# A change to a kernel

A Trainium2 kernel in Tile. Each change is traced through the code before it is run; then its result is given, and at the end why.

## The inputs

From the reference program:

~~~python
D_MODEL = 1024
BATCH = 1
SEQ = 512
DEPTH = 1
GRID_W = 64
CTX_LEN = 256
N_Q_HEADS = 8
N_KV_HEADS = 2
HEAD_DIM = 64
GROUP = N_Q_HEADS // N_KV_HEADS
ATTN_DIM = N_Q_HEADS * HEAD_DIM
KV_DIM = N_KV_HEADS * HEAD_DIM
CONV_DIM = D_MODEL - ATTN_DIM
MIX_DIM = ATTN_DIM + CONV_DIM
CONV_K = 3
OFF_K = ATTN_DIM
OFF_V = OFF_K + KV_DIM
OFF_B = OFF_V + KV_DIM
OFF_C = OFF_B + CONV_DIM
OFF_U = OFF_C + CONV_DIM
MIX_IN_DIM = OFF_U + CONV_DIM
D_FF = 2816
N_MOD = 9
ROPE_THETA = 10000.0
Q_BLOCK = 128
ATTN_SCALE = HEAD_DIM ** -0.5
EPS = 1e-6
D_MIX = D_MODEL
RET_HEADS = 4
RET_WIDTH = D_MIX // 2
RET_DK = RET_WIDTH // RET_HEADS
RET_DV = RET_WIDTH // RET_HEADS
GLA_HEADS = 4
GLA_WIDTH = D_MIX - RET_WIDTH
GLA_DV = GLA_WIDTH // GLA_HEADS
GLA_DK = GLA_DV // 2
GLA_RANK = 16
GLA_GATE_NORM = 16.0
CHUNK = 64
ROPE_BASE = 10000.0
N_KEYS = 128
N_EXPERTS = N_KEYS * N_KEYS
PEER_HEADS = 8
PEER_TOPK = 16
PEER_DQ = 256
PEER_BLOCK = 128
N_MOD_2 = 6
IN_COLS = sum(IN_SIZES)
def setup_inputs(seed=0):
    out = dict(first_inputs(seed))
    for name, value in second_inputs(seed + 1).items():
        if name != "x":
            out[name + "_2"] = value
    return out
def setup_inputs(seed=0):
    import zlib
    import numpy as np
    out = dict(_drawn_inputs(seed))
    spreads = {}
    factors = {'norm_ffn1': 4.836,
     'q_norm': 8.0,
     'k_norm': 8.0,
     'attn_out_norm': 3.888,
     'conv_out_norm': 3.896,
     'norm_ffn2': 5.283,
     'norm1_w_2': 5.11,
     'norm2_w_2': 4.561,
     'gla_gk_bias_f_2': 7.121,
     'gla_gk_bias_b_2': 7.716,
     'norm_f_w_2': 2.837}
    for name, (base, spread) in spreads.items():
        noise = np.random.default_rng([zlib.crc32(name.encode()), seed]).standard_normal(out[name].shape)
        drawn = base * np.exp(spread * noise) if base else spread * noise
        out[name] = __import__('jax').numpy.asarray(drawn.astype(out[name].dtype))
    for name, factor in factors.items():
        out[name] = (out[name] * factor).astype(out[name].dtype)
    return out
~~~

## The kernel

This version passes the check below. Parts that the changes do not touch are left out, as marked.

~~~python
from contextlib import ExitStack
import numpy as np
import concourse.bass as bass
import concourse.tile as tile
from concourse import mybir
F32 = mybir.dt.float32
F16 = mybir.dt.float16
U32 = mybir.dt.uint32
I32 = mybir.dt.int32
AF = mybir.ActivationFunctionType
ALU = mybir.AluOpType
AX = mybir.AxisListType.X
MUL, ADD, SUB = ALU.mult, ALU.add, ALU.subtract
P = 128
D = 1024
KT = 8
T = 512
NT = 4
TC = 256
# ... lines 20 to 23 left out
WS = 64.0
AS = 0.125
US = 4.0
# ... lines 27 to 34 stand in the diff
    j = np.arange(P)[:, None]
    i = np.arange(P)[None, :]
    f = np.float32
# ... lines 38 to 51 left out
    row, col = (t // 64).astype(f), (t % 64).astype(f)
# ... lines 53 to 66 left out
class Rot:
    def __init__(self, items):
        self.items, self.i = items, 0
    def __call__(self):
        r = self.items[self.i % len(self.items)]
        self.i += 1
        return r
# ... lines 74 to 81 left out
    def f(self, *shape, at=0):
        n = int(np.prod(shape))
        assert at + n <= self.n
        return shp(self.ap[:, at:at + n], shape)
    def h(self, *shape, at=0):
        n = int(np.prod(shape))
        assert at % 2 == 0 and n % 2 == 0 and at + n <= 2 * self.n
        return shp(self.ap[:, at // 2:(at + n) // 2].bitcast(F16), shape)
# ... lines 90 to 93 left out
def build(tc, A, cst, coff, out, stop=None, dbg=None):
# ... lines 95 to 98 left out
    psp = es.enter_context(tc.tile_pool(name="psp", bufs=1, space=bass.MemoryType.PSUM))
    drp = es.enter_context(tc.tile_pool(name="drp", bufs=1, space=bass.MemoryType.DRAM))
    es.enter_context(tc.manual_schedule())
    es.enter_context(nc.allow_non_contiguous_dma(reason="strided weight tiles"))
    V, S, G, PE, SP = nc.vector, nc.scalar, nc.gpsimd, nc.tensor, nc.sync
    arena = sb.tile([P, NARENA], F32, name="arena")
    holes = [(0, NARENA)]
    def al(n, top=False):
        n = -(-n // 8) * 8
        for i in (range(len(holes) - 1, -1, -1) if top else range(len(holes))):
            o, m = holes[i]
            if m >= n:
                if top:
                    holes[i] = (o, m - n)
                    b = Buf(arena[:, o + m - n:o + m], o + m - n, n)
                else:
                    holes[i] = (o + n, m - n)
                    b = Buf(arena[:, o:o + n], o, n)
                if holes[i][1] == 0:
                    holes.pop(i)
                return b
        raise MemoryError(f"arena: {n} wanted, {holes}")
    def fr(*bs):
        for b in bs:
            holes.append((b.off, b.n))
        holes.sort()
        i = 0
        while i + 1 < len(holes):
            if holes[i][0] + holes[i][1] == holes[i + 1][0]:
                holes[i] = (holes[i][0], holes[i][1] + holes[i + 1][1])
                holes.pop(i + 1)
            else:
                i += 1
    def room(n):
        return any(m >= n for _, m in holes)
    banks = [psp.tile([P, 512], F32, name=f"bank{i}") for i in range(8)]
    def checkpoint(name, ap):
        if dbg is not None and name in dbg:
            n = ap.shape[1:]
            o = dbg[name][:ap.shape[0], :int(np.prod(n))]
            if len(n) > 1:
                o = shp(o, tuple(n))
            G.dma_start(o, ap)
        if stop == name:
            raise Stop
    def mm(o, l, r, start=True, stop=True):
        PE.matmul(o, l, r, start=start, stop=stop)
    def tr(o, i):
        PE.transpose(o, i, (ident if i.dtype == F32 else ident16)[:i.shape[0], :i.shape[0]])
    def mm3(o, ws, xs, first=True, last=True):
        n = len(ws)
        for k in range(n):
            (wh, wl), (xh, xl) = ws[k], xs[k]
            mm(o, wh, xh, first and k == 0, False)
            mm(o, wh, xl, False, False)
            mm(o, wl, xh, False, last and k == n - 1)
    def act(o, i, f=AF.Copy, **kw):
        S.activation(o, i, f, **kw)
# ... lines 157 to 163 left out
    def stt(o, a, s, b, op0, op1):
        V.scalar_tensor_tensor(o, a, s, b, op0=op0, op1=op1)
    def tt(o, a, b, op, e=None):
        (e or V).tensor_tensor(o, a, b, op=op)
    def tsc(o, a, s, op, s2=None, op2=None, e=None):
        if op2 is None:
            (e or V).tensor_scalar(o, a, s, None, op0=op)
        else:
            (e or V).tensor_scalar(o, a, s, s2, op0=op, op1=op2)
    W4 = {k: v[0] for k, v in A.items() if len(v.shape) == 4}
    W = {k: (v[0] if len(v.shape) == 3 and v.shape[0] == 1 else v) for k, v in A.items()}
    def cdma(o, key, eng=None):
        a, n = coff[key]
        (eng or S).dma_start(o, cst[:, a:a + n])
    NSTG, NSPL = 2, 5
    stg_free = [al(2048) for _ in range(NSTG)]
    raw_free = []
    spl_free = [al(2048) for _ in range(NSPL)]
    q_load, q_raw, q_split = [], [], []
    staged, ready = {}, {}
    def pump_load():
        while q_load and stg_free:
            key, fn = q_load.pop(0)
            staged[key] = stg_free.pop(0)
            fn(staged[key])
            q_split.append(key)
    def pump_raw():
        while q_raw and raw_free:
            key, fn = q_raw.pop(0)
# ... lines 193 to 212 stand in the diff
            before = len(ready)
            pump_split(1)
            assert len(ready) > before, (key, q_split[:3], len(spl_free), len(stg_free), list(staged))
        return ready[key]
# ... lines 217 to 222 left out
    def done(key):
        spl_free.append(ready.pop(key))
    def ring(lst, n, size=2048):
        while len(lst) > n:
            fr(lst.pop())
        while len(lst) < n:
            lst.append(al(size))
    def wload(key, w, r0, nk, c0, ncol, scale=WS):
        src = w[r0:r0 + nk * P, c0:c0 + ncol].rearrange("(k p) c -> p k c", p=P)
        info[key] = (nk * ncol, scale)
        q_load.append((key, lambda b: SP.dma_start(b.f(nk, ncol), src)))
    def rload(key, eng):
        kind, c, h = key
        src = W["w_ada" if kind == "ada" else "w_mod_2"][512 * h:512 * h + 512, 512 * c:512 * c + 512]
        q_raw.append((key, lambda b: eng.dma_start(b.f(4, 512), src.rearrange("(k p) c -> p k c", p=P))))
    def wk(b, nk, ncol, c0, n=P):
        h, l = b.h(nk, ncol), b.h(nk, ncol, at=2048)
        return [(h[:, k, c0:c0 + n], l[:, k, c0:c0 + n]) for k in range(nk)]
    small = lambda n: al(n).f(n)
    ident, ones, iota = small(P), small(P), small(P)
    ident16 = al(64).h(P)
    vec, mods, mods2, sc, eps, mcol = small(256), small(144), small(96), small(32), small(8)[:, 0:1], small(64)
    rst = al(768).f(768)
    tmpb = [al(512) for _ in range(3)]
    tmps = [b.f(512) for b in tmpb]
    tmp = Rot(tmps)
    m3 = mods.rearrange("p (n j) -> p n j", j=2)
    m23 = mods2.rearrange("p (n j) -> p n j", j=2)
    mcv = mcol.rearrange("p (a k) -> p a k", k=8)
# ... lines 252 to 255 left out
    def vrow(t, name, ap, n):
        S.dma_start(rows[t][r[t]:r[t] + n, :], ap)
        vi[name] = 128 * t + r[t]
        r[t] += n
    r8 = lambda ap: ap.rearrange("(r p) -> r p", p=P)
# ... lines 261 to 274 left out
    for ch in range(11):
# ... lines 276 to 288 left out
    vrow(1, "b_mod", r8b(A["b_mod_2"]), 48)
    vrow(1, "final_norm", r8(A["final_norm"]), 8)
    vrow(1, "norm1", r8b(A["norm1_w_2"]), 8)
# ... lines 292 to 297 stand in the diff
    V.memset(eps, EPS)
    V.tensor_copy(ident16, ident)
    for t in range(2):
        tr(banks[t][:, 0:P], rows[t])
        V.tensor_copy(vec[:, P * t:P * t + P], banks[t][:, 0:P])
    col = lambda name, n=0: vec[:, vi[name] + n:vi[name] + n + 1]
# ... lines 304 to 306 left out
    XA, XB, XC = slice(0, 256), slice(256, 512), slice(512, 768)
    def ssq(r_, src, first):
        if first:
            act(r_, src, AF.Square)
        else:
            t = tmp()[:, :src.shape[-1]]
            act(t, src, AF.Square)
            tt(r_, r_, t, ADD)
    def rstd(r_, n, bank):
        b = bank[:, :r_.shape[-1]]
        mm(b, ones, r_)
        act(r_, b, AF.Sqrt, bias=eps, scale=1.0 / n)
        V.reciprocal(r_, r_)
    def split(src, hi, lo, add=0.0):
        if isinstance(add, float):
            act(hi, src)
            tt(lo, src, hi, SUB)
        else:
            act(hi, src, AF.Identity, bias=add)
            stt(lo, src, add, hi, ADD, SUB)
# ... lines 327 to 329 left out
        late = None
# ... lines 331 to 341 left out
        for _ in modnorm_g(*args):
# ... lines 343 to 345 left out
    def step(g, n=1):
        for _ in range(n):
            if next(g, 1):
                return
    def drain(g):
        for _ in g:
            pass
# ... lines 353 to 358 left out
    def hpair(b, n):
        return b.h(KT, n), b.h(KT, n, at=KT * n)
    hk = lambda h, cs=slice(None): [(h[0][:, k, cs], h[1][:, k, cs]) for k in range(h[0].shape[1])]
    b_x, b_c = al(4096), al(2048)
    xT, cT = b_x.f(KT, T), b_c.f(KT, TC)
    bk = Rot(banks)
    def to_features(tok, dst, bk=bk):
# ... lines 366 to 371 left out
    for hh, cs in ((0, XA), (1, XB)):
# ... lines 373 to 384 left out
        kind, c, h = key
# ... lines 386 to 398 left out
        m, bias = mods_of(kind)
# ... lines 400 to 416 left out
        b, b2 = banks[2 * n], banks[2 * n + 1]
# ... lines 418 to 441 left out
    for key in items[:36]:
# ... lines 443 to 445 left out
    b_h, b_hc = al(4096), al(2048)
    hx, hc = hpair(b_h, T), hpair(b_hc, TC)
    coef(0, "norm_ffn1", m3, 1, 0)
    coef(1, "norm_ffn1", m3, 1, 1)
    for cs in (XA, XB):
        drain(modnorm_x(cs, 0, m3, 0, 0))
# ... lines 452 to 469 left out
        for ch in range(11):
# ... lines 471 to 501 left out
    def ffn_out(tag, acts, ctx, gx, gc, hook, post, more=None, stat=None):
# ... lines 503 to 531 left out
        for i, cs in enumerate(([XC] if ctx else []) + [XA, XB]):
# ... lines 533 to 543 left out
        fr(*acts)
    acts = ffn("f1", True, mhook)
    coef(0, "norm_mix", m3, 4, 0)
# ... lines 547 to 554 stand in the diff
    for n in range(8):
        for hh in range(2):
            wload(("f2o", n, hh), W["w_ffn2_out"], 11 * P * hh, 11, P * n, P)
    for ch in (2, 3, 4, 5, 0, 1, 6, 7, "lr", 9, 8, 10, 11, 12, 13):
# ... lines 559 to 564 left out
    def mix_norm(cs):
# ... lines 566 to 569 left out
        else:
            drain(modnorm_x(cs, 0, m3, 3, 0))
# ... lines 572 to 589 left out
    IW = 1.0 / WS
    ring(spl_free, len(spl_free) + 2)
    fr(b_c)
    b_h2 = al(4096)
    h2 = hpair(b_h2, T)
# ... lines 595 to 602 stand in the diff
    cdma(b_rp.f(128, at=128), "sin1", SP)
# ... lines 604 to 617 stand in the diff
        mm3(b[:, 0:256], tok(hc, a), mixw[2])
        act(b_kc.f(2, 128)[:, a], b[:, 0:128], scale=IW)
        put_v(a, b[:, 128:256])
    rstd(rst[:, XB], D, banks[7])
    mix_norm(XB)
    for ch in range(2):
# ... lines 624 to 736 stand in the diff
        q = qT[:, h, P * a:P * a + P]
        n, s_ = nm(), spair()
        for j in range(2):
# ... lines 740 to 749 left out
    def ptrans(a, h, p):
        pt = ptr_().h(6, 2, P)
        for j in range(2):
# ... lines 753 to 755 left out
            src = b[:, 0:384].rearrange("p (s t) -> p s t", s=3)
            hi = pt[:, 3 * j:3 * j + 3, 0]
# ... lines 758 to 760 left out
    def pv(a, h, pt):
        o = obk[:, 64 * h:64 * h + 64]
        g = h // 4
        for st in range(6):
            mm(o, pt[:, st, 0], vv[:, st, g, 0], st == 0, False)
            mm(o, pt[:, st, 0], vv[:, st, g, 1], False, False)
            mm(o, pt[:, st, 1], vv[:, st, g, 0], False, st == 5)
        if h == 7:
# ... lines 769 to 836 stand in the diff
    ring(raw_free, 2)
    for key in items:
        rload(key, G)
    pump_raw()
    b_hc, b_c, b_ct = al(2048), al(2048), al(2048)
    hc, cT, ctok = hpair(b_hc, TC), b_c.f(KT, TC), b_ct.f(2, D)
    SP.dma_start(ctok, A["ctx_2"][0].rearrange("(a p) d -> p a d", p=P))
    def mid():
        rstd(rst[:, XB], D, banks[7])
        drain(modnorm_x(XB, 0, m3, 6, 0))
# ... lines 847 to 869 left out
    b_kc, b_cn, b_T, b_gu, b_r2, b_M, b_Q = al(8), al(512), al(768), al(512), al(512), al(512), al(1024)
# ... lines 871 to 884 left out
    cdma(b_r2.f(256, at=256), "sin2", SP)
# ... lines 886 to 929 left out
        r_ = r12[:, cs]
# ... lines 931 to 934 left out
    def norm2x(cs):
        drain(modnorm_g(xT[:, :, cs], r12[:, cs], 0, m23, 0, 0, hx[0][:, :, cs], hx[1][:, :, cs]))
# ... lines 937 to 948 left out
    pb, tb, sb_ = Rot(banks[0:3]), Rot(banks[3:5]), Rot(banks[5:7])
# ... lines 950 to 966 left out
    def to_act(dst, scale=IW, f=AF.Copy):
# ... lines 968 to 971 left out
        cb, sn = (t_[:, a:a + 1].to_broadcast([P, 4, 64]) for t_ in (cos2, sin2))
# ... lines 973 to 985 left out
    b_ro = [al(256) for _ in range(3)]
    b_kT, b_qT = al(2048), al(2048)
    kT, qT = b_kT.f(4, T), b_qT.f(4, T)
    drain(tokproj("rk", hc, range(2), to_act(rkc, IW * RKS)))
# ... lines 990 to 993 left out
    for a, _ in enumerate(tokproj("rk", hx, range(NT), to_act(rk, IW * RKS))):
# ... lines 995 to 1000 left out
    drain(tokproj("rv", hc, range(2), to_act(rvc)))
# ... lines 1002 to 1008 left out
    for a, _ in enumerate(tokproj("rv", hx, range(NT), to_act(rv))):
# ... lines 1010 to 1020 left out
    drain(fx)
# ... lines 1022 to 1046 left out
    rs_ = ret_states()
    for a, _ in enumerate(tokproj("rq", hx, range(NT), to_act(rq))):
# ... lines 1049 to 1055 left out
    for a, _ in enumerate(tokproj("rg", hx, range(NT), to_act(rg, IW, AF.Silu))):
# ... lines 1057 to 1059 left out
    drain(rs_)
# ... lines 1061 to 1095 left out
    drain(gkp)
# ... lines 1097 to 1104 left out
        ef, st = e.f(512), rst[:, 512 + 4 * c:516 + 4 * c]
# ... lines 1106 to 1108 left out
        V.tensor_reduce(st, ev, axis=AX, op=ADD)
        act(st, st, AF.Sqrt, bias=eps, scale=1.0 / P)
# ... lines 1111 to 1152 left out
    for _ in tokproj("gk", hx, range(NT), to_act(gk)):
# ... lines 1154 to 1163 left out
    drain(rc)
# ... lines 1165 to 1233 left out
    for i, _ in enumerate(tokproj("gv", hc, range(2), to_act(gvc))):
        gk_T(i)
    for i, _ in enumerate(tokproj("gv", hx, range(NT), to_act(gv))):
# ... lines 1237 to 1248 left out
    for _ in tokproj("gg", hx, range(NT), to_act(gg, IW, AF.Silu)):
        step(gs)
    units_done("gg")
    drain(gs)
# ... lines 1253 to 1257 left out
    X = [b.f(2, 2, P) for b in b_X[:2]]
# ... lines 1259 to 1262 left out
        cs = slice(P * c, P * c + P)
# ... lines 1264 to 1321 left out
    drain(gc_)
# ... lines 1323 to 1347 left out
    drain(na)
# ... lines 1349 to 1360 left out
    T0, ND, NB = P + EX, T - P - EX, (T - P - EX) // 32
    NE, GE = P, 8
    NGR = NE // GE
    ring(spl_free, 2)
    b_DT = [al(1024) for _ in range(2)]
    b_dn = [al(1024) for _ in range(2)]
    sscr = drp.tile([NPRE - NRES, P, ND], F32, name="sscr")
# ... lines 1368 to 1375 stand in the diff
        if e < NE:
            SP.dma_start(b_dn[e % 2].f(D), W["peer_down_2"][P * e:P * e + P, :])
            se[0] += 1
    def s_tr():
# ... lines 1380 to 1385 stand in the diff
        for i in range(2):
            b = trp()
            for k in range(4):
# ... lines 1389 to 1394 stand in the diff
    def s_lo():
        while trb:
            pe, dl, b, bv, dh = trb.pop(0)
# ... lines 1398 to 1402 left out
    def s_mm(half):
# ... lines 1404 to 1406 left out
        if half == 0:
            sb_now[0] = sbk()
        b, ks_ = sb_now[0], range(4 * half, 4 * half + 4)
        mm3(b[:, 0:ND], [(dh[:, k], dl[:, k]) for k in ks_], [Xd[k] for k in ks_], half == 0, half == 1)
# ... lines 1411 to 1424 stand in the diff
    act(negi, ident, scale=-IW)
    def sp(n=1):
        for _ in range(n):
            if se[2] < NPRE:
                pieces[se[3] % 4]()
                se[3] += 1
    for _ in range(2):
# ... lines 1432 to 1441 left out
        for half in range(2):
# ... lines 1443 to 1466 left out
    def bg(n):
        while n and bgq:
            g_ = bgq[0]
            if next(g_, 1):
# ... lines 1471 to 1477 stand in the diff
    for h in range(8):
        w = need(("wq", h))
        qs = b_q[0].f(2, T)
# ... lines 1481 to 1521 left out
    for gr in range(NGR):
# ... lines 1523 to 1551 left out
    for m_, c_ in ((8.0, 8.0), (5.0, 14.0), (3.0, 22.0), (1.0, 38.0)):
# ... lines 1553 to 1556 left out
    V.tensor_reduce(mx, ts_, axis=AX, op=ADD)
# ... lines 1558 to 1564 left out
    ix = [b_ix.ap[:, 0:P].bitcast(I32), b_ix.ap[:, P:P + EX].bitcast(I32)]
# ... lines 1566 to 1604 left out
    def gates(a, hook):
        hk_ = b_hk[a % 2].h(4, P)
        for q0_ in range(EX // 4 if a == 1 else 0, 32, 2):
# ... lines 1608 to 1617 left out
            for q, oh, gh in two:
# ... lines 1619 to 1622 left out
                t_ = P * a + 4 * q - T0
# ... lines 1624 to 1626 left out
    b_acc, b_ac, b_gx = [al(D), al(D)], al(P + EX), al(EX)
    b_row = [al(D) for _ in range(3)]
    ac = [b_ac.f(P), b_ac.f(EX, at=P)]
    def spread():
        for s_ in range(NS):
# ... lines 1632 to 1634 left out
    def acc_init(g_):
        for q in range(2):
            b = gbk()
            for k in range(4):
                for i in range(2):
                    x_ = hx[i][:, 4 * q + k, 0:P] if g_ == 0 else hx1.h(2, KT, P)[:, i, 4 * q + k]
# ... lines 1641 to 1658 stand in the diff
                act(c_, c_, AF.Gelu)
                tt(c_, c_, gw[:, 0].rearrange("p k h -> p (k h)") if g_ == 0 else b_gx.f(EX), MUL)
# ... lines 1661 to 1667 stand in the diff
    V.tensor_reduce(fold, ident.rearrange("p (s t) -> p t s", t=EX), axis=AX, op=ADD)
    fetch = gen_fetch()
    nf = [0]
    def fetch_to(n):
        while nf[0] < n:
            step(fetch)
            nf[0] += 1
    gcnt = [0]
# ... lines 1676 to 1685 stand in the diff
    spread()
    gates(1, ghook)
    gates_flush()
# ... lines 1689 to 1693 left out
    for a in (2, 3):
        decode(a)
        if a == 3:
            fr(b_i, b_eq, b_if, b_ij, *b_pf)
            ring(spl_free, 8 - len(ready), 1024)
# ... lines 1699 to 1705 stand in the diff
        if gr < NGR:
            SP.dma_start(b_Gt[hf].f(NB, 4, 32),
                         gscr[:, :, GE * gr + 4 * hf:GE * gr + 4 * hf + 4, :].rearrange("b p i t -> p b i t"))
    def s_back(e):
        if NRES <= e < NPRE and e not in sg:
            sg[e] = al(ND, top=True)
            SP.dma_start(sg[e].f(ND), sscr[e - NRES])
# ... lines 1713 to 1718 stand in the diff
        t = tmp()[:, 0:ND]
        stt(t.rearrange("p (b t) -> p b t", t=32), sg[e].f(NB, 32), GS, gt, MUL, MUL)
        wt[e] = (sg[e].h(ND), sg[e].h(ND, at=ND))
        act(wt[e][0], t)
        wlo.append((wt[e][1], t, wt[e][0]))
        if e % 4 == 3:
            load_gates(e // GE + 1, e // 4 % 2)
    wlo = []
# ... lines 1727 to 1737 stand in the diff
        w_lo()
        sp(1)
        pump_split(1)
    w_lo()
    lo_pe[0] = False
    while se[2] < NPRE:
# ... lines 1744 to 1752 stand in the diff
                us = [need(("up", gr, k // 2, i)) for i in range(2)]
            b = gbk()
            ws = []
            for e in range(GE):
                u = us[e // 4]
                ws.append([u.h(4, 256, at=at)[:, e % 4, P * (k % 2):P * (k % 2) + P] for at in (0, 1024)])
            mm3(b[:, 0:ND], ws, [wt[GE * gr + e] for e in range(GE)])
            if k % 2:
# ... lines 1761 to 1813 stand in the diff
        "w_ffn2_out", "final_norm", "c_2", "ctx_2", "c_ctx_2", "w_mod_2", "b_mod_2", "norm1_w_2", "norm2_w_2", "w_in_2",
        "ret_decay_f_2", "ret_decay_b_2", "gla_gk_up_f_2", "gla_gk_bias_f_2", "gla_gk_up_b_2", "gla_gk_bias_b_2",
        "w_out_2", "peer_w_q_2", "peer_k1_2", "peer_k2_2", "peer_down_2", "peer_up_2", "norm_f_w_2"]
# ... lines 1817 to 1833 left out
~~~

## The check

Each version is built for the chip and then run in the instruction-level simulator with its race detector on. The run must end, and the outputs must be finite and agree with the reference within bounds. A version can fail by a data race, a semaphore race, a deadlock, NaN or inf, wrong values, a read of memory that it has not written, or a refusal by the build. The simulator fills memory that was never written with NaN and refuses most reads of bytes that still belong to an earlier tile. Tile gives a tile its slot at its first write; tiles of one tag take their slots in the order in which the code first writes them, while other ready work may be reordered; a deadlock over slots is found when the kernel is built.

## Change 1, to the kernel above

~~~diff
--- before.py
+++ after.py
@@ -27,8 +27,11 @@
 GS = 16.0
 GW = 32768.0
 EX = 32
-NPRE, NRES, LEAD = 54, 2, 14
-NTR = 12
+NPRE, NRES, LEAD = 48, 2, 14
+TAIL = 8
+NSPM = 4
+NUP, NROW = 8, 6
+NTR, GF = 12, 42
 PRE = (4, 2, 2)
 def constants():
     c = {}
@@ -193,20 +196,35 @@
             staged[key] = raw_free.pop(0)
             fn(staged[key])
     info = {}
+    half = []
+    def pump_hi():
+        pump_load()
+        if not (q_split and spl_free):
+            return False
+        key = q_split.pop(0)
+        b, s = staged.pop(key), spl_free.pop(0)
+        m, sc_ = info[key]
+        hi, lo = s.h(m), s.h(m, at=s.n)
+        for c in range(0, m, 1024):
+            c = slice(c, min(c + 1024, m))
+            act(hi[:, c], b.f(m)[:, c], scale=sc_)
+            half.append((lo[:, c], b.f(m)[:, c], sc_, hi[:, c], MUL, SUB))
+        half.append((key, b, s))
+        return True
+    def pump_lo():
+        while half:
+            x_ = half.pop(0)
+            if len(x_) > 3:
+                stt(*x_)
+            else:
+                key, b, ready[key] = x_
+                stg_free.append(b)
+                pump_load()
     def pump_split(n=99):
         pump_load()
-        while q_split and spl_free and n > 0:
-            key = q_split.pop(0)
-            b, s = staged.pop(key), spl_free.pop(0)
-            m, sc_ = info[key]
-            hi, lo = s.h(m), s.h(m, at=s.n)
-            for c in range(0, m, 1024):
-                e = min(c + 1024, m)
-                act(hi[:, c:e], b.f(m)[:, c:e], scale=sc_)
-                stt(lo[:, c:e], b.f(m)[:, c:e], sc_, hi[:, c:e], MUL, SUB)
-            ready[key] = s
-            stg_free.append(b)
-            pump_load()
+        while n > 0 and (half or (q_split and spl_free)):
+            half or pump_hi()
+            pump_lo()
             n -= 1
     def need(key):
         while key not in ready:
@@ -292,6 +310,7 @@
     vrow(1, "norm2", r8b(A["norm2_w_2"]), 8)
     vrow(1, "attn_out", r8b(A["attn_out_norm"]), 4)
     vrow(1, "conv_out", r8b(A["conv_out_norm"]), 4)
+    vrow(1, "norm_f", r8(A["norm_f_w_2"]), 8)
     vrow(1, "conv_w", A["conv_w"][0].rearrange("c (r p) -> (c r) p", p=P), 12)
     cdma(iota, "iota")
     V.memset(ones, 1.0)
@@ -547,8 +566,9 @@
     coef(1, "norm_mix", m3, 4, 1)
     for ch in (2, 0, 1, 5, 7, 6, 8, 3, 4):
         wload(("mix", ch), W["w_mix_in"], 0, KT, 256 * ch, 256)
-    for n in range(4):
-        wload(("mixo", n), W["w_mix_out"], 0, KT, 256 * n, 256)
+    for t in range(2):
+        for n in range(2):
+            wload(("mixo", 1 - t, n), W["w_mix_out"], 512 - 512 * t, 4, 512 * n, 512)
     for ch in range(11):
         for g in range(2):
             wload(("f2", ch, g), W["w_ffn2_in"], 0, KT, DFF * g + 256 * ch, 256)
@@ -595,8 +615,8 @@
     b_qT, b_kT, b_v = al(8 * 256), al(2 * 2 * 384), al(6 * 128)
     qT, kT, vv = b_qT.h(8, T), b_kT.h(2, 2, 768), b_v.h(6, 2, 2, 64)
     b_qk = [al(640) for _ in range(NT)]
-    b_kc, b_ro, b_t1, b_t2 = al(256), al(640), al(640), al(640)
-    b_q2, b_k2, b_sm = [al(512) for _ in range(2)], [al(256) for _ in range(3)], al(96)
+    b_kc, b_ro, b_t1, b_t2 = al(256), al(512), al(640), al(512)
+    b_q2, b_k2, b_sm = [al(512) for _ in range(2)], [al(256) for _ in range(3)], al(64)
     b_rp = al(256 + 128)
     cos1, sin1, g2 = b_rp.f(NT, 32), b_rp.f(NT, 32, at=128), b_rp.f(2, 64, at=256)
     cdma(b_rp.f(128), "cos1", SP)
@@ -604,14 +624,60 @@
     SP.dma_start(g2[:, 0, :], A["q_norm"].to_broadcast([P, 64]))
     SP.dma_start(g2[:, 1, :], A["k_norm"].to_broadcast([P, 64]))
     tsc(g2[:, 0, :], g2[:, 0, :], 0.125, MUL)
-    tbk = Rot(banks[0:4])
-    gbk = Rot(banks[4:6])
-    rbk = Rot(banks[6:8])
+    tbk, rbk, gbk = Rot(banks[0:4]), Rot(banks[4:6]), Rot(banks[7:8])
     tok = lambda h, a: [(x_[:, P * a:P * a + P], y_[:, P * a:P * a + P]) for x_, y_ in hk(h)]
     def put_v(st, src):
         vs = src.rearrange("p (g d) -> p g d", g=2)
         act(vv[:, st, :, 0, :], vs, scale=IW)
         stt(vv[:, st, :, 1, :], vs, IW, vv[:, st, :, 0, :], MUL, SUB)
+    gq = lambda i, n: g2[:, i:i + 1, :].to_broadcast([P, n, 64])
+    ss = b_sm.f(6, 10)
+    def hstat(x, n, r_):
+        t = b_t1.f(n, 64)
+        act(t, x, AF.Square)
+        V.tensor_reduce(r_, t, axis=AX, op=ADD)
+        act(r_, r_, AF.Sqrt, bias=eps, scale=1.0 / 64)
+        V.reciprocal(r_, r_)
+    def hscale(x, n, r_, i):
+        tt(x, x, r_.unsqueeze(2).to_broadcast([P, n, 64]), MUL)
+        tt(x, x, gq(i, n), MUL, G if i else V)
+    def rope1(x, n, a):
+        x01, ro = x.rearrange("p h (f t) -> p h f t", t=2), b_ro.f(8, 32, 2)[:, 0:n]
+        r1, r2 = b_t1.f(n, 32), b_t2.f(2, 8, 32)[:, :, 0:n]
+        cb, sb_ = (t_[:, a:a + 1].to_broadcast([P, n, 32]) for t_ in (cos1, sin1))
+        for i, (ca, cc, op) in enumerate(((cb, sb_, SUB), (sb_, cb, ADD))):
+            tt(r2[:, i], x01[:, :, :, 1], cc, MUL, G)
+            tt(r1, x01[:, :, :, 0], ca, MUL)
+            tt(ro[:, :, :, i], r1, r2[:, i], op)
+        return b_ro.f(8, 64)[:, 0:n]
+    def put_k(st, src):
+        k2 = b_k2[st % 3].h(2, 2, 2, 64)
+        act(k2[:, :, 0, 0, :], src)
+        tt(k2[:, :, 1, 0, :], src, k2[:, :, 0, 0, :], SUB)
+        G.tensor_copy(k2[:, :, :, 1, :], k2[:, :, :, 0, :])
+    def tr_k(st):
+        k2, b = b_k2[st % 3].h(2, 2, 2, 64), rbk().bitcast(F16)
+        for g in range(2):
+            for i in range(2):
+                tr(b[:, P * (2 * g + i):P * (2 * g + i) + P], k2[:, g, i].rearrange("p a b -> p (a b)"))
+        V.tensor_copy(kT[:, :, :, P * st:P * st + P], b[:, 0:512].rearrange("p (g i t) -> p g i t", g=2, i=2))
+    def k_heads(a):
+        x = b_qk[a].f(10, 64)
+        hstat(x, 10, ss[:, a])
+        hscale(x[:, 8:10], 2, ss[:, a, 8:10], 1)
+        put_k(2 + a, rope1(x[:, 8:10], 2, a))
+    def q_heads(a):
+        x = b_qk[a].f(10, 64)[:, 0:8]
+        hscale(x, 8, ss[:, a, 0:8], 0)
+        rf = rope1(x, 8, a)
+        q2 = b_q2[a % 2].h(8, 2, 64)
+        act(q2[:, :, 0, :], rf)
+        tt(q2[:, :, 1, :], rf, q2[:, :, 0, :], SUB)
+    def tr_q(a):
+        q2, b = b_q2[a % 2].h(8, 2, 64), rbk().bitcast(F16)
+        for h in range(8):
+            tr(b[:, P * h:P * h + P], q2[:, h].rearrange("p a b -> p (a b)"))
+        act(qT[:, :, P * a:P * a + P], b.rearrange("p (h t) -> p h t", h=8))
     mixw = {2: wk(need(("mix", 2)), KT, 256, 0, 256)}
     for a in range(2):
         b = tbk()
@@ -624,113 +690,84 @@
         mixw[ch] = wk(need(("mix", ch)), KT, 256, 0, 256)
     for a in range(NT):
         b, b2 = tbk(), tbk()
+        mm3(b2[:, 0:256], tok(hx, a), mixw[2])
         mm3(b[:, 0:256], tok(hx, a), mixw[0])
         mm3(b[:, 256:512], tok(hx, a), mixw[1])
-        mm3(b2[:, 0:256], tok(hx, a), mixw[2])
-        act(b_qk[a].f(640)[:, 0:512], b, scale=IW)
         act(b_qk[a].f(640)[:, 512:640], b2[:, 0:128], scale=IW)
         put_v(2 + a, b2[:, 128:256])
+        act(b_qk[a].f(640)[:, 0:512], b, scale=IW)
+        if a == 0:
+            hstat(b_kc.f(4, 64), 4, ss[:, 4, 0:4])
+            hscale(b_kc.f(4, 64), 4, ss[:, 4, 0:4], 1)
+            for i in range(2):
+                put_k(i, b_kc.f(2, 2, 64)[:, i])
+        if a == 1:
+            for i in range(2):
+                tr_k(i)
+        if a > 1:
+            tr_k(a)
+        if a == 3:
+            q_heads(0)
+        k_heads(a)
         pump_split(1)
     for ch in range(3):
         done(("mix", ch))
-    fr(b_hc)
-    def hnorm(x, n, ss):
-        t = b_t1.f(n, 64)
-        act(t, x, AF.Square)
-        V.tensor_reduce(ss, t, axis=AX, op=ADD)
-        act(ss, ss, AF.Sqrt, bias=eps, scale=1.0 / 64)
-        V.reciprocal(ss, ss)
-        tt(x, x, ss.unsqueeze(2).to_broadcast([P, n, 64]), MUL)
-    gq = lambda i, n: g2[:, i:i + 1, :].to_broadcast([P, n, 64])
-    trq = []
-    def put_k(st, n, src):
-        k2 = b_k2[st % 3].h(2, 2, 2, 64)
-        act(k2[:, :, 0, 0, :], src)
-        tt(k2[:, :, 1, 0, :], src, k2[:, :, 0, 0, :], SUB)
-        G.tensor_copy(k2[:, :, :, 1, :], k2[:, :, :, 0, :])
-        trq.append(lambda: tr_k(st, k2))
-    def tr_k(st, k2):
-        b = rbk().bitcast(F16)
-        for g in range(2):
-            for i in range(2):
-                tr(b[:, P * (2 * g + i):P * (2 * g + i) + P], k2[:, g, i].rearrange("p a b -> p (a b)"))
-        V.tensor_copy(kT[:, :, :, P * st:P * st + P], b[:, 0:512].rearrange("p (g i t) -> p g i t", g=2, i=2))
-    def ctx_keys():
-        hnorm(b_kc.f(4, 64), 4, b_sm.f(4, at=48))
-        kc = b_kc.f(2, 2, 64)
-        tt(b_kc.f(4, 64), b_kc.f(4, 64), gq(1, 4), MUL, G)
-        for a in range(2):
-            put_k(a, 2, kc[:, a])
-    def heads(a):
-        x = b_qk[a].f(10, 64)
-        hnorm(x, 10, b_sm.f(10, at=12 * a))
-        tt(x[:, 0:8], x[:, 0:8], gq(0, 8), MUL)
-        tt(x[:, 8:10], x[:, 8:10], gq(1, 2), MUL, G)
-        x01 = b_qk[a].f(10, 32, 2)
-        ro, r1, r2 = b_ro.f(10, 32, 2), b_t1.f(10, 32), b_t2.f(2, 10, 32)
-        cb, sb_ = (t_[:, a:a + 1].to_broadcast([P, 10, 32]) for t_ in (cos1, sin1))
-        for i, (ca, cc, op) in enumerate(((cb, sb_, SUB), (sb_, cb, ADD))):
-            tt(r2[:, i], x01[:, :, :, 1], cc, MUL, G)
-            tt(r1, x01[:, :, :, 0], ca, MUL)
-            tt(ro[:, :, :, i], r1, r2[:, i], op)
-        rf = b_ro.f(10, 64)
-        put_k(2 + a, 1, rf[:, 8:10])
-        q2 = b_q2[a % 2].h(8, 2, 64)
-        act(q2[:, :, 0, :], rf[:, 0:8])
-        tt(q2[:, :, 1, :], rf[:, 0:8], q2[:, :, 0, :], SUB)
-        trq.append(lambda: tr_q(a, q2))
-    def tr_q(a, q2):
-        b = rbk().bitcast(F16)
-        for h in range(8):
-            tr(b[:, P * h:P * h + P], q2[:, h].rearrange("p a b -> p (a b)"))
-        act(qT[:, :, P * a:P * a + P], b.rearrange("p (h t) -> p h t", h=8))
+    ring(spl_free, max(0, NSPM - len(ready)))
+    fr(b_hc, b_kc)
     b_gc, b_cu, b_sc = al(2 * 512), al(4 * 514), al(2048)
     cu, scn = b_cu.f(4, 514), b_sc.f(4, T)
     V.memset(cu[:, :, 0:1], 0.0)
     V.memset(cu[:, :, 513:514], 0.0)
-    i = 0
-    for kind, ch in (("c", 5), ("u", 7), ("c", 6), ("u", 8), ("b", 3), ("b", 4)):
-        w = need(("mix", ch))
-        for q in range(2):
-            b = gbk()
-            mm3(b, wk(w, KT, 256, P * q), hk(hx))
-            n = 2 * ((ch - 3) % 2) + q
-            if kind == "c":
-                act(b_gc.f(2, 512)[:, q], b, scale=IW)
-            elif kind == "u":
-                stt(cu[:, n, 1:513], b, IW, b_gc.f(2, 512)[:, q], MUL, MUL)
-                act(scn[:, n], cu[:, n, 1:513], scale=col("conv_w", 4 + n))
-                stt(scn[:, n], cu[:, n, 0:512], col("conv_w", n), scn[:, n], MUL, ADD)
-                stt(scn[:, n], cu[:, n, 2:514], col("conv_w", 8 + n), scn[:, n], MUL, ADD)
-            else:
-                stt(scn[:, n], b, IW, scn[:, n], MUL, MUL)
-                ssq(rst[:, 0:512], scn[:, n], n == 0)
-            while trq:
-                trq.pop(0)()
-            if i == 0:
-                ctx_keys()
-            elif i % 2 and i < 8:
-                heads(i // 2)
-            i += 1
-        done(("mix", ch))
-        pump_split(1)
-    fr(b_h, *b_qk, b_kc, b_ro, b_t1, b_t2, *b_q2, *b_k2, b_sm, b_rp, b_gc, b_cu)
-    checkpoint("sc", b_sc.f(2048))
-    rstd(rst[:, 0:512], 512, gbk())
-    def conv_norm(k):
-        t = tmp()
-        stt(t, scn[:, k, :], col("conv_out", k), rst[:, 0:512], MUL, MUL)
-        split(t, h2[0][:, 4 + k], h2[1][:, 4 + k])
+    tsc(mcv[:, 2, :], m3[:, 40:48, 0], IW, MUL)
+    def gemms():
+        for kind, ch in (("c", 5), ("u", 7), ("c", 6), ("u", 8), ("b", 3), ("b", 4)):
+            w = need(("mix", ch))
+            for q in range(2):
+                b, w_, x_ = gbk(), wk(w, KT, 256, P * q), hk(hx)
+                mm3(b, w_[0:4], x_[0:4], True, False)
+                yield
+                mm3(b, w_[4:8], x_[4:8], False, True)
+                n = 2 * ((ch - 3) % 2) + q
+                if kind == "c":
+                    act(b_gc.f(2, 512)[:, q], b, scale=IW)
+                elif kind == "u":
+                    stt(cu[:, n, 1:513], b, IW, b_gc.f(2, 512)[:, q], MUL, MUL)
+                    act(scn[:, n], cu[:, n, 1:513], scale=col("conv_w", 4 + n))
+                    stt(scn[:, n], cu[:, n, 0:512], col("conv_w", n), scn[:, n], MUL, ADD)
+                    stt(scn[:, n], cu[:, n, 2:514], col("conv_w", 8 + n), scn[:, n], MUL, ADD)
+                else:
+                    stt(scn[:, n], b, IW, scn[:, n], MUL, MUL)
+                    ssq(rst[:, 0:512], scn[:, n], n == 0)
+                if q:
+                    done(("mix", ch))
+                    pump_split(1)
+                yield
+        rstd(rst[:, 0:512], 512, gbk())
+        for k in range(4):
+            t = tmp()
+            stt(t, scn[:, k, :], col("conv_out", k), rst[:, 0:512], MUL, MUL)
+            split(t, h2[0][:, 4 + k], h2[1][:, 4 + k])
+            if k == 1:
+                yield
+        yield
+        for n in range(KT):
+            b, w = gbk(), wk(need(("mixo", 1, n // 4)), 4, 512, P * (n % 4))
+            mm3(b, w, hk(h2)[4:8])
+            stt(xT[:, n], b, mcv[:, 2, n:n + 1], xT[:, n], MUL, ADD)
+            if n % 4 == 3:
+                done(("mixo", 1, n // 4))
+                pump_split(1)
+            yield
     b_su, b_gr = al(192), al(512)
     grow = b_gr.f(512)
     SP.dma_start(grow, A["attn_out_norm"].to_broadcast([P, 512]))
     sums, nm = b_su.f(NT, 8, 2), Rot([b_su.f(8, at=64 + 8 * i) for i in range(4)])
     ss4, rs = b_su.f(8, at=96), b_su.f(NT, 8, at=104)
-    b_at = [al(512) for _ in range(NT)]
+    b_at = b_qk
     b_p = [al(768) for _ in range(4)]
     b_pt = [al(768) for _ in range(3)]
     pr, ptr_ = Rot(b_p), Rot(b_pt)
-    spair, pbk = Rot([(banks[0], banks[1]), (banks[2], banks[3])]), Rot(banks[4:6])
+    spair, pbk = Rot([(banks[0], banks[1]), (banks[2], banks[3])]), rbk
     obk = banks[6]
     def scores(a, h):
         g = h // 4
@@ -769,68 +806,80 @@
             tt(rs[:, a], sums[:, a, :, 0], sums[:, a, :, 1], ADD)
             V.reciprocal(rs[:, a], rs[:, a])
             tt(b_at[a].f(8, 64), obk.rearrange("p (h d) -> p h d", h=8), rs[:, a].unsqueeze(2).to_broadcast([P, 8, 64]), MUL)
-    def attn_norm(a):
-        at = b_at[a].f(512)
-        st = ss4[:, a:a + 1]
-        act(b_p[a % 4].f(512), at, AF.Square, accum_out=st)
+    def attn_norm(tiles):
+        for a in tiles:
+            act(b_p[a % 4].f(512), b_at[a].f(512), AF.Square, accum_out=ss4[:, a:a + 1])
+        st = ss4[:, tiles[0]:tiles[-1] + 1]
         act(st, st, AF.Sqrt, bias=eps, scale=1.0 / 512)
         V.reciprocal(st, st)
-        stt(at, at, st, grow, MUL, MUL)
-        b = pbk()
-        for k in range(4):
-            tr(b[:, P * k:P * k + P], at[:, P * k:P * k + P])
-        split(b.rearrange("p (k t) -> p k t", k=4), h2[0][:, 0:4, P * a:P * a + P], h2[1][:, 0:4, P * a:P * a + P])
-    tsc(mcv[:, 2, :], m3[:, 40:48, 0], IW, MUL)
-    def proj(tag, n, cs, src, gate, b):
-        w = wk(need((tag, n // 2)), KT, 256, P * (n % 2))
+        for a in tiles:
+            at = b_at[a].f(512)
+            stt(at, at, ss4[:, a:a + 1], grow, MUL, MUL)
+            b = pbk()
+            for k in range(4):
+                tr(b[:, P * k:P * k + P], at[:, P * k:P * k + P])
+            split(b.rearrange("p (k t) -> p k t", k=4), h2[0][:, 0:4, P * a:P * a + P], h2[1][:, 0:4, P * a:P * a + P])
+    def proj(n, cs, b):
+        w = wk(need(("mixo", 0, n // 4)), 4, 512, P * (n % 4))
         o = b[:, 0:256]
-        mm3(o, w, hk(src, cs))
-        stt(xT[:, n, cs], o, gate[:, n:n + 1], xT[:, n, cs], MUL, ADD)
+        mm3(o, w, hk(h2, cs)[0:4])
+        stt(xT[:, n, cs], o, mcv[:, 2, n:n + 1], xT[:, n, cs], MUL, ADD)
         ssq(rst[:, cs], xT[:, n, cs], n == 0)
+    gm = gemms()
+    tr_k(4)
+    step(gm)
+    tr_k(5)
+    step(gm)
+    tr_q(0)
     q0, q1, q2_ = [], [], []
     for i in range(8 * NT + 3):
         if i < 8 * NT:
             q0.append(scores(i // 8, i % 8))
+        step(gm)
         if q0 and (len(q0) > 1 or i >= 8 * NT):
             q1.append(expo(*q0.pop(0)))
+        if i < 24 and i % 8 == 1:
+            q_heads(1 + i // 8)
+        if i < 24 and i % 8 == 6:
+            tr_q(1 + i // 8)
         if q1 and (len(q1) > 2 or i >= 8 * NT):
             q2_.append(ptrans(*q1.pop(0)))
         if q2_ and (len(q2_) > 1 or i >= 8 * NT):
             pv(*q2_.pop(0))
-        if 1 <= i <= 4:
-            conv_norm(i - 1)
-        if i == 20:
-            attn_norm(0)
-            attn_norm(1)
-        if i >= 26 and i <= 30:
-            proj("mixo", i - 26, XA, h2, mcv[:, 2, :], banks[7])
+        if i == 24:
+            attn_norm([0, 1])
+    drain(gm)
+    pa_ = 0
     while q1 or q2_:
         if q1:
             q2_.append(ptrans(*q1.pop(0)))
         pv(*q2_.pop(0))
-    attn_norm(2)
-    attn_norm(3)
+        proj(pa_, XA, banks[7])
+        pa_ += 1
+    attn_norm([2, 3])
+    checkpoint("sc", b_sc.f(2048))
     checkpoint("mx", h2[0])
+    fr(b_ro, b_t1, b_t2, *b_q2, *b_k2, b_sm, b_rp, b_gc, b_cu)
+    ring(spl_free, 6 - len(ready))
     mbk = Rot([banks[7], banks[0], banks[1]])
-    for n in range(5, 8):
-        proj("mixo", n, XA, h2, mcv[:, 2, :], mbk())
+    for n in range(pa_, 8):
+        proj(n, XA, mbk())
     coef(0, "norm_ffn2", m3, 7, 0)
-    b_h = al(4096)
-    hx = hpair(b_h, T)
     na = None
     for n in range(8):
-        proj("mixo", n, XB, h2, mcv[:, 2, :], mbk())
+        proj(n, XB, mbk())
         if n == 0:
             rstd(rst[:, XA], D, banks[4])
             na = modnorm_x(XA, 0, m3, 6, 0)
         step(na, 2)
-        if n % 2:
-            done(("mixo", n // 2))
-            if n > 4:
-                pump_split(1)
+        if n % 4 == 3:
+            done(("mixo", 0, n // 4))
+        if n > 4:
+            pump_split(1)
     drain(na)
     checkpoint("x2", b_x.f(4096))
     fr(b_h2, b_sc, b_su, b_gr, *b_at, *b_p, *b_pt, b_qT, b_kT, b_v)
+    ring(spl_free, 7 - len(ready))
     hxk = hk(hx)
     b_m1 = al(512)
     macc = [b_m1.f(512)]
@@ -1368,8 +1417,8 @@
     b_sp = [al(ND) for _ in range(3)]
     sg, se, trb = {}, [0, 0, 0, 0], []
     Xd = [(h_[:, T0:], l_[:, T0:]) for h_, l_ in hxk]
-    trp = Rot(banks[0:3])
-    sbk = Rot(banks[3:5])
+    trp = Rot(banks[0:2])
+    sbk = Rot(banks[2:4])
     lo_pe = [False]
     def dn_load():
         e = se[0]
@@ -1380,6 +1429,7 @@
         e = se[1]
         se[1] += 1
         if e >= NE:
+            s_act()
             return
         dn, dt_ = b_dn[e % 2].f(D), b_DT[e % 2]
         dh, dl = dt_.h(KT, P), dt_.h(KT, P, at=1024)
@@ -1389,6 +1439,8 @@
                 d_ = dn[:, P * (4 * i + k):P * (4 * i + k) + P]
                 PE.matmul(b[:, P * k:P * k + P], d_, ident, start=k == 0, stop=k == 3, is_transpose=True)
             bv = b.rearrange("p (k e) -> p k e", k=4)
+            if i == 0:
+                s_act()
             act(dh[:, 4 * i:4 * i + 4], bv, scale=WS)
             trb.append((lo_pe[0], dl[:, 4 * i:4 * i + 4], b, bv, dh[:, 4 * i:4 * i + 4]))
         dn_load()
@@ -1411,14 +1463,18 @@
         if half == 0:
             return
         se[2] += 1
-        if NRES <= e < NPRE:
-            o = b_sp[e % 3].f(ND)
-            act(o, b[:, 0:ND], AF.Gelu, scale=IW)
-            S.dma_start(sscr[e - NRES], o)
-        else:
-            sg[e] = al(ND, top=True)
-            act(sg[e].f(ND), b[:, 0:ND], AF.Gelu, scale=IW)
-    sb_now = [None]
+        s_pend.append((e, b))
+    def s_act():
+        while s_pend:
+            e, b = s_pend.pop(0)
+            if NRES <= e < NPRE:
+                o = b_sp[e % 3].f(ND)
+                act(o, b[:, 0:ND], AF.Gelu, scale=IW)
+                S.dma_start(sscr[e - NRES], o)
+            else:
+                sg[e] = al(ND, top=True)
+                act(sg[e].f(ND), b[:, 0:ND], AF.Gelu, scale=IW)
+    sb_now, s_pend = [None], []
     pieces = (s_tr, lambda: s_mm(0), s_lo, lambda: s_mm(1))
     b_ni = al(64)
     negi = b_ni.h(P)
@@ -1471,7 +1527,7 @@
                 bgq.remove(g_)
             else:
                 n -= 1
-    gbk = Rot(banks[5:8])
+    gbk = Rot(banks[4:8])
     def finish_h():
         rstd(rst[:, XB], D, banks[7])
         drain(modnorm_x(XB, 0, m23, 3, 0))
@@ -1641,18 +1697,17 @@
                     mm(b[:, P * k:P * k + P], x_, ident16, i == 0, i == 1)
             copy(b_acc[g_].f(D)[:, 512 * q:512 * q + 512], b)
     def gen_fetch():
-        nr = len(b_row)
         jobs_ = [(u, g_, j) for u in range(2) for g_ in range(2) for j in range((P, EX)[g_])]
-        def issue(n):
-            if n < len(jobs_):
-                u, g_, j = jobs_[n]
-                G.indirect_dma_start(out=b_row[n % nr].f(D), out_offset=None,
-                                     in_=W["peer_up_2" if u else "peer_down_2"],
-                                     in_offset=bass.IndirectOffsetOnAxis(ap=ix[g_][:, j:j + 1], axis=0))
-        for n in range(nr):
-            issue(n)
-        for n, (u, g_, j) in enumerate(jobs_):
-            row, acc, c_ = b_row[n % nr].f(D), b_acc[g_].f(D), ac[g_]
+        todo, held = list(jobs_), {}
+        for u, g_, j in jobs_:
+            while todo and b_row:
+                job = todo.pop(0)
+                held[job] = b_row.pop(0)
+                G.indirect_dma_start(out=held[job].f(D), out_offset=None,
+                                     in_=W["peer_up_2" if job[0] else "peer_down_2"],
+                                     in_offset=bass.IndirectOffsetOnAxis(ap=ix[job[1]][:, job[2]:job[2] + 1], axis=0))
+            b_ = held.pop((u, g_, j))
+            row, acc, c_ = b_.f(D), b_acc[g_].f(D), ac[g_]
             if u == 0:
                 V.scalar_tensor_tensor(row, row, 1.0, acc, op0=MUL, op1=MUL, accum_out=c_[:, j:j + 1])
             elif j == 0:
@@ -1661,7 +1716,7 @@
                 tsc(acc, row, c_[:, 0:1], MUL)
             else:
                 stt(acc, row, c_[:, j:j + 1], acc, MUL, ADD)
-            issue(n + nr)
+            b_row.append(b_)
             yield
     b_fo = al(EX)
     fold = b_fo.f(EX)
@@ -1676,10 +1731,11 @@
     def ghook():
         gcnt[0] += 1
         sp(2 if gcnt[0] % 8 else 3)
-        if gcnt[0] > 4 and gcnt[0] % 2:
+        pump_lo()
+        if 4 < gcnt[0] < GF:
             fetch_to(nf[0] + 1)
-        elif len(ready) < 8:
-            pump_split(1)
+        if gcnt[0] % 3 == 0:
+            pump_hi()
     decode(0)
     acc_init(0)
     decode(1)
@@ -1699,7 +1755,8 @@
         gates(a, ghook)
         gates_flush()
     fr(*b_Gs, *b_oh, *b_hk, b_i4)
-    ring(spl_free, 10 - len(ready), 1024)
+    ring(spl_free, NUP - len(ready), 1024)
+    b_row.extend(al(D) for _ in range(NROW - 3))
     b_Gt = [al(4 * ND) for _ in range(2)]
     wt = {}
     def load_gates(gr, hf):
@@ -1713,6 +1770,8 @@
     def w_hi(e):
         if e >= NE:
             return
+        if e not in sg:
+            s_act()
         s_back(e)
         s_back(e + GE)
         gt = b_Gt[e // 4 % 2].f(NB, 4, 32)[:, :, e % 4, :]
@@ -1727,11 +1786,15 @@
     def w_lo():
         if wlo:
             tt(*wlo.pop(0), SUB)
+    for n in range(NTR):
+        sp()
+        pump_lo()
+        if n % 3 == 1:
+            pump_hi()
     load_gates(0, 0)
-    load_gates(0, 1)
     for e in range(GE):
         s_back(e)
-    sp(NTR)
+    load_gates(0, 1)
     w_hi(0)
     for e in range(1, GE):
         w_hi(e)
@@ -1744,9 +1807,58 @@
         sp()
     n0, ntot = nf[0], 2 * (P + EX)
     nst = NGR * KT
-    wts = [1 if st < NPRE - GE - LEAD or st > NE - GE - LEAD else 2.6 for st in range(nst - 3)] + [0] * 3
+    wts = [1 if st < NPRE - GE - LEAD or st > NE - GE - LEAD else 3.4 for st in range(nst - TAIL)] + [0] * TAIL
     plan = [n0 + round((ntot - n0) * sum(wts[:st + 1]) / sum(wts)) for st in range(nst)]
+    tbanks = [(banks[2 * i], banks[2 * i + 1]) for i in (0, 0, 1, 2)]
+    def tail_k(k, cs):
+        x_ = xT[:, k, cs]
+        ssq(rst[:, cs], x_, k == 0)
+        act(x_, x_, scale=col("norm_f", k))
+    def tail_T(k, a):
+        tr(tbanks[a][k // 4][:, P * (k % 4):P * (k % 4) + P], xT[:, k, P * a:P * a + P])
+    def tail_out(tiles):
+        b, rs_ = gbk(), rst[:, 512:516]
+        for a in tiles:
+            mm(b[:, a:a + 1], rst[:, P * a:P * a + P], ones[:, 0:1])
+        rs_ = rs_[:, tiles[0]:tiles[-1] + 1]
+        act(rs_, b[:, tiles[0]:tiles[-1] + 1], AF.Sqrt, bias=eps, scale=1.0 / D)
+        V.reciprocal(rs_, rs_)
+        for n, a in enumerate(tiles):
+            for i in range(2):
+                o, s_ = b_ot[a].f(2, 512)[:, i], rs_[:, n:n + 1]
+                if i:
+                    act(o, tbanks[a][i], scale=s_)
+                else:
+                    tsc(o, tbanks[a][i], s_, MUL)
+                (S if i else SP).dma_start(out[0, P * a:P * a + P, 512 * i:512 * i + 512], o)
+    def tail_fetched():
+        act(rst[:, 520:521], eps, AF.Sqrt)
+        r_, late = rst[:, 0:T0], None
+        for k in range(KT):
+            b = banks[k % 4]
+            x_, t = xT[:, k, 0:T0], r_ if k == 0 else tmp()[:, 0:T0]
+            tr(b[:, 0:P], b_acc[0].f(D)[:, P * k:P * k + P])
+            mm(b[:, P:T0], b_acc[1].f(D)[:, P * k:P * k + P], fold)
+            stt(x_, b[:, 0:T0], m23[:, 40 + k, 0:1], x_, MUL, ADD)
+            if late is not None:
+                tt(r_, r_, late, ADD)
+            late = t if k else None
+            act(t, x_, AF.Square)
+            act(x_, x_, scale=col("norm_f", k))
+            if k % 4 == 3:
+                yield
+        tt(r_, r_, late, ADD)
+        yield
+        for k in range(KT):
+            tail_T(k, 0)
+        yield
+        tail_out([0])
+        yield
     for gr in range(NGR):
+        if gr == NGR - 1:
+            gbk = Rot(banks[6:8])
+            b_ot = [al(D) for _ in range(NT)]
+            tf = tail_fetched()
         for k in range(KT):
             st = gr * KT + k
             if k % 2 == 0:
@@ -1761,53 +1873,37 @@
                 for i in range(2):
                     done(("up", gr, k // 2, i))
             go_ = se[2] < min(NE, GE * (gr + 1) + k + LEAD)
+            f_ = iter(range(nf[0], plan[st]))
+            some = lambda: next(f_, None) is not None and fetch_to(nf[0] + 1)
             if go_:
                 s_tr()
                 s_mm(0)
+                some()
                 s_lo()
             stt(xT[:, k, T0:], b[:, 0:ND], g2c[:, k:k + 1], xT[:, k, T0:], MUL, ADD)
             if go_:
+                some()
                 s_mm(1)
             w_hi(GE * (gr + 1) + k)
+            some()
+            w_lo()
+            pump_hi()
+            some()
+            pump_lo()
             fetch_to(plan[st])
-            w_lo()
-            pump_split(1)
+            if gr == NGR - 1:
+                tail_k(k, slice(T0, T))
+                if st >= nst - TAIL:
+                    step(fetch)
+                    step(tf)
+                if k > 4:
+                    for a in range(1, NT):
+                        for q in ((0, 1, 2, 3, 4) if k == 5 else (k - 1,)):
+                            tail_T(q, a)
         fr(*[sg.pop(GE * gr + e) for e in range(GE)])
-    fetch_to(ntot)
-    step(fetch)
-    for g_, nt_ in ((0, P), (1, EX)):
-        for q in range(2):
-            b = banks[2 * g_ + q]
-            for k in range(4):
-                kk = 4 * q + k
-                a_ = b_acc[g_].f(D)[:, P * kk:P * kk + P]
-                if g_ == 0:
-                    tr(b[:, P * k:P * k + P], a_)
-                else:
-                    mm(b[:, EX * k:EX * k + EX], a_, fold)
-            for k in range(4):
-                kk = 4 * q + k
-                o = xT[:, kk, P * g_:P * g_ + nt_]
-                stt(o, b[:, nt_ * k:nt_ * k + nt_], m23[:, 40 + kk, 0:1], o, MUL, ADD)
-    fr(b_h, *b_DT, *b_dn, *b_Gt, *b_row, *b_acc, *b_sp)
-    checkpoint("x6", b_x.f(4096))
-    b_gn = al(D)
-    S.dma_start(b_gn.f(D), A["norm_f_w_2"].unsqueeze(0).to_broadcast([P, D]))
-    b_ot = [al(D) for _ in range(2)]
-    for a in range(NT):
-        o = b_ot[a % 2].f(D)
-        st = rst[:, 4 * a:4 * a + 4]
-        pr = [banks[4 * (a % 2)], banks[4 * (a % 2) + 1]]
-        for i in range(2):
-            for k in range(4):
-                tr(pr[i][:, P * k:P * k + P], xT[:, 4 * i + k, P * a:P * a + P])
-            act(o[:, 512 * i:512 * i + 512], pr[i], AF.Square, accum_out=st[:, i:i + 1])
-        tt(st[:, 0:1], st[:, 0:1], st[:, 1:2], ADD)
-        act(st[:, 0:1], st[:, 0:1], AF.Sqrt, bias=eps, scale=1.0 / D)
-        V.reciprocal(st[:, 0:1], st[:, 0:1])
-        for i in range(2):
-            stt(o[:, 512 * i:512 * i + 512], pr[i], st[:, 0:1], b_gn.f(D)[:, 512 * i:512 * i + 512], MUL, MUL)
-        SP.dma_start(out[0, P * a:P * a + P, :], o)
+    for a in range(1, NT):
+        tail_T(KT - 1, a)
+    tail_out([1, 2, 3])
     es.close()
 _INS = ["x", "c", "ctx", "c_ctx", "w_ada", "b_ada", "norm_ffn1", "w_ffn1_in", "w_ffn1_out", "norm_mix", "w_mix_in",
         "q_norm", "k_norm", "conv_w", "attn_out_norm", "conv_out_norm", "w_mix_out", "norm_ffn2", "w_ffn2_in",
~~~

### Trace

1. Hunks in order.
 - Constants: `NPRE` 54 to 48; new `TAIL`, `NSPM`, `NUP`, `NROW`, `GF`.
 - `pump_split` divided into `pump_hi`/`pump_lo` around a list `half`.
 - `vrow(1, "norm_f", ...)`, 8 rows.
 - `mixo` weights re-cut: keys `(1,n)`, `(0,n)`, 4 x 512 each.
 - Attention scratch: `b_ro`, `b_t2` 512, `b_sm` 64; `rbk` banks 4-5, `gbk` bank 7; `k_heads`, `q_heads`, `tr_k`, `tr_q`; `fr(b_hc, b_kc)`; `gemms` generator; `b_at = b_qk`; `b_h` kept.
 - Attention loop, `attn_norm(tiles)`, `proj`, `ring` counts 4, 6, 7.
 - PEER: `trp` banks 0-1, `sbk` 2-3, `gbk` 4-7; `s_act`/`s_pend`; `gen_fetch` with `held`; `b_row` 3 to 6; `ghook`; `NTR` loop.
 - Tail: `tail_k`, `tail_T`, `tail_out`, `tail_fetched`; the old epilogue is removed.

2. `half`. `pump_hi` appends 6-tuples, then `(key, b, s)`. `pump_lo` runs `stt(lo, b, sc_, hi, MUL, SUB)`, matching the old operands. `key, b, ready[key] = x_` binds left to right, so `key` exists when indexed. The staging buffer returns only there, so no load overwrites it early. `need` calls `pump_split(1)`, and `half or pump_hi()` then `pump_lo()` raises `len(ready)` by one even with a pending item.

3. Is `half` rebound? `def s_mm(half)` is a parameter. A line `for half in range(2):` at eight spaces sits between left-out lines 1432-1441 and 1443-1466. If it lies in a nested function it is local; if in a loop of `build` itself, `half` would become an int. The deciding lines are left out; a background queue `bgq` of generators is served just below, but that settles nothing.

4. `ring` with a pending item or a negative count. `ring(lst, -1)` would pop an empty list. First use: 7 split buffers (5 + 2), three in `mixw`, four split during the a loop, so ready = 4 after `done`; `max(0, 4-4)` = 0 frees three, leaving total 4. Then `6 - len(ready)` and `7 - len(ready)` stay positive with ready at most 4 and 6. In the gates, one hook per iteration gives 12, 16, 16 calls, if the left-out body calls it once. At 27 `pump_hi` runs and at 28 `pump_lo`, so nothing pends at `decode(3)`. At 42 hi, 43 lo, end 44; total 8, `NUP - len(ready)` not negative. The `NTR` loop has hi at n = 10 and lo at 11. No surplus appears.

5. `mixo` mapping. t=0 gives key 1, rows 512 on, the conv half; `gemms` uses `hk(h2)[4:8]`. Key 0 has rows 0-511 with `[0:4]`. A load has 2048 elements, and lo sits at `s.n` = 2048, matching `wk`'s `at=2048`. Queue order 5,7,6,8,3,4, then (1,0),(1,1),(0,0),(0,1) is the order of need, with 4 buffers.

6. Key slots `b_k2[st % 3]`. a=0 writes st 0, 1, 2 in slots 0, 1, 2. a=1: `tr_k(0)`, `tr_k(1)`, then st 3 in slot 0. a=2: `tr_k(2)`, st 4 in slot 1. a=3: `tr_k(3)`, st 5 in slot 2. `tr_k(4)`, `tr_k(5)` follow before `scores(0, 0)`. Each slot is read before rewriting.

7. Shapes. `b_ro.f(8,32,2)` = 512, `b_t2.f(2,8,32)` = 512, `b_sm.f(6,10)` = 60 of 64. `hstat(x, 10, ss[:, a])` runs before any scaling; `q_heads(a)` reads `ss[:, a, 0:8]` later. GpSimd operands here (`b_t2`, `b_qk`, `b_kc`, `b_k2`, `cos1`, `sin1`, `g2`) lie in SBUF, so its ban on PSUM is kept.

8. Queries: `q_heads(1..3)` at i = 1, 9, 17; `tr_q` at 6, 14, 22; first scores of those tiles at 8, 16, 24. `b_at[a]` overlays `b_qk[a]`: `pv(1,7)` (index 15) falls at i = 19, while `q_heads(1)` was at 1. For a=3: i = 17 against 31 and later.

9. `attn_norm([0,1])` at i = 24 writes `b_p[0]`, `b_p[1]`. Live there: indices 22, 23 in slots 2, 3; index 21 (slot 1) was already read by `ptrans`. `pv` has reached 20, beyond 15. This closes.

10. Bank 7 holds a group open across a yield: `mm3(..., True, False)` then `mm3(..., False, True)`. The Trainium skill's PSUM page says a second `first_mm` in one bank and quadrant would clear the bits. Between the halves other work uses banks 0-3, 4-5 and 6; `proj(..., banks[7])` comes after `drain(gm)`. `gemms` has 24 + 2 + 8 = 34 yields against 2 + 35 steps. `rst[:, 0:512]` is finished before `proj` reuses XA.

11. Leftovers: after i = 34 only index 31 remains in `q2_`, so one `proj(0, XA)` and `pa_` = 1; n = 1..7 follow. `hx` is rewritten by `modnorm_x` only after `gemms` finished reading it.

12. `s_pend`. `s_mm(1)` pends (e, bank). The next `s_tr` calls `s_act` before `s_mm(0)` takes the other bank, so two banks suffice. `trp` with two banks: `s_lo` empties `trb` before the next `s_tr`. In the main loop `go_` begins at st = 27 (27+22 > 48) and se[2] leads `w_hi`'s e = st+8. Spilled e = 47 is read back at st = 31, after the flush at 27. The last, e = 127, pends until `w_hi(127)` at st = 119: `if e not in sg: s_act()` writes it.

13. `gen_fetch`. A job takes a buffer from `b_row`, computes and appends it. Issue order follows `jobs_`, so the current job is always held. The WAR against the vector read is tracked in the arena by Tile. Weights are zero over the last 8 steps, so plan reaches 320 at st = 119; `b_acc` is final before the tail.

14. Tail order, gr = 15. k=0: `tail_fetched` 0-3; k=1: 4-7; k=2: last add into `rst[:, 0:160]`; k=3: `tail_T(·, 0)` to banks 0-1; k=4: `tail_out([0])`; k=5: q 0-4 of a = 1..3; then q 5, 6, and 7 after the loop. Tile a=1 spans columns 128-255: 128-159 final at k=1, the rest by `tail_k`. Every q transposed has been scaled. Banks: a=1 on 0-1 after a=0's read, a=2 on 2-3, a=3 on 4-5, `gbk` 6-7. No overlap remains.

15. `late` across a yield: `tail_k` takes one `tmp()` and the resumed generator another; three buffers hold. Squares precede the `norm_f` scaling in both paths, and `rs_` = 1/sqrt(sum/D + eps) per token via `rst` as stationary and `ones[:, 0:1]`. The output is x * norm_f * rstd, as before. A per-partition scale on a Copy activation is already used for `conv_w`.

16. Space. `b_ot` takes 4096 words at gr = 15, when live `sg` has fallen from about 30 to 8 buffers of 352, roughly 7,700 words freed. `NARENA` is left out, so neither the total nor the fragmentation can be formed. Row count on t=1 printed: 48+8+8+8+4+4+8+12 = 100, under 128 with left-out rows unknown.

17. Weighing: no printed line yields a fault. Remaining risks are the arena, and the name `half`. The riskiest new access is the tail's transposing of a=1 columns 128-159 next to banks 0-1; it closes by `step(tf)` finishing at k ≤ 4 ahead of `if k > 4`. The forecast is a pass.

Verdict before the run: it passes the check (chance of passing: 77 in 100).

### Result

The version passed the check.

## Why change 1 passed

A near version produced NaN or inf:

~~~text
NonfiniteError: arena_65 has 252 nan elements, 0.5126953125%
~~~

From that version to this one:

~~~diff
--- before.py
+++ after.py
@@ -617,5 +617,5 @@
     b_qk = [al(640) for _ in range(NT)]
     b_kc, b_ro, b_t1, b_t2 = al(256), al(512), al(640), al(512)
-    b_q2, b_k2, b_sm = [al(512) for _ in range(2)], [al(256) for _ in range(2)], al(64)
+    b_q2, b_k2, b_sm = [al(512) for _ in range(2)], [al(256) for _ in range(3)], al(64)
     b_rp = al(256 + 128)
     cos1, sin1, g2 = b_rp.f(NT, 32), b_rp.f(NT, 32, at=128), b_rp.f(2, 64, at=256)
@@ -652,10 +652,10 @@
         return b_ro.f(8, 64)[:, 0:n]
     def put_k(st, src):
-        k2 = b_k2[st % 2].h(2, 2, 2, 64)
+        k2 = b_k2[st % 3].h(2, 2, 2, 64)
         act(k2[:, :, 0, 0, :], src)
         tt(k2[:, :, 1, 0, :], src, k2[:, :, 0, 0, :], SUB)
         G.tensor_copy(k2[:, :, :, 1, :], k2[:, :, :, 0, :])
     def tr_k(st):
-        k2, b = b_k2[st % 2].h(2, 2, 2, 64), rbk().bitcast(F16)
+        k2, b = b_k2[st % 3].h(2, 2, 2, 64), rbk().bitcast(F16)
         for g in range(2):
             for i in range(2):
@@ -827,4 +827,5 @@
         ssq(rst[:, cs], xT[:, n, cs], n == 0)
     gm = gemms()
+    tr_k(4)
     step(gm)
     tr_k(5)
~~~

The place where the near version goes wrong is the key hand-off between `put_k` and `tr_k`. At a=0 three tiles (st 0, 1, 2) are put before any transpose; `b_k2[st % 3]` gives each its own slot. The loop transposes st 0 and 1 at a=1, st 2 at a=2, st 3 at a=3. The printed `tr_k(4)` and `tr_k(5)` finish the set before `scores(0, 0)`, so all six 128-column blocks of `kT` are written.

The near version differs in exactly those lines. Without `tr_k(4)`, columns 512 to 639 of `kT` are never written under that name, yet the second 384-column half of the scores covers st 3 to 5. The message fits: 252 / 0.005126953125 = 49152 = 128 x 384. Only 252 NaN, far under the 16384 values of one block, so older arena bytes read as fp16 are the likely source; the message does not name the read. With `st % 2`, `put_k(2)` would also overwrite st 0 before `tr_k(0)`, giving wrong finite keys; that fault alone was not run.

The deciding rule comes from the code: each key tile needs its own live slot and exactly one transpose before the scores.

On a chip. No chip run of this version is shown, and a pass in the simulator leaves that open.

The trace in hindsight. The forecast was right. Step 6 covers the deciding place: it ran `st % 3` through every tile and placed `tr_k(4)` and `tr_k(5)` before the first scores; the near version lacks the third slot and `tr_k(4)`, but has `tr_k(5)`. Recounts agree: 34 yields against 37 steps, `pv` index 20 at i = 24, e = 127 flushed at st = 119, 320 fetches done at st = 119. Step 3 (the name `half`), the hook count in step 4 and the arena and row totals in step 16 rested on left-out lines; the pass shows that none of them broke this build, but it does not confirm the counts. Step 17 named the tail transposes as riskiest, while the near run points at the key tiles.

To carry over. When a deferred queue of transposes is replaced by hand-placed calls, list every tile index once for its write, its slot and its transpose, and check that none is missing before the first consumer and that no slot is refilled before its transpose.
